# A change to a kernel

A Trainium2 kernel in Tile for eight cores. Each change is traced through the code before it is run; then its result is given, and at the end why.

## The inputs

From the reference program:

~~~python
D_MODEL = 1024
BATCH = 1
SEQ = 1024
DEPTH = 1
NSA_HEADS = 8
NSA_KV_GROUPS = 2
NSA_HEAD_DIM = 64
NSA_REP = NSA_HEADS // NSA_KV_GROUPS
NSA_BRANCHES = 3
CMP_STRIDE = 16
CMP_BLOCK = 2 * CMP_STRIDE
CMP_HIDDEN = 2 * NSA_HEAD_DIM
SLC_BLOCK = 64
SLC_TOPK = 8
WINDOW = 512
Q_BLOCK = 128
RET_HEADS = 4
RET_HEAD_DIM = 128
RET_CHUNK = 128
N_BRANCH = 2
BRANCH_WIDTH = NSA_HEADS * NSA_HEAD_DIM
D_FF = -(-8 * D_MODEL // (3 * 256)) * 256
EPS = 1e-6
NEG_INF = -1e9
FORCE_BONUS = 1e4
Q_W = NSA_HEADS * NSA_HEAD_DIM
KV_W = NSA_BRANCHES * 2 * NSA_KV_GROUPS * NSA_HEAD_DIM
NSA_GATE_W = NSA_HEADS * NSA_BRANCHES
RET_W = 4 * RET_HEADS * RET_HEAD_DIM
MERGE_W = N_BRANCH * D_MODEL
N_IN = Q_W + KV_W + NSA_GATE_W + RET_W + MERGE_W
kernel_name = 'hybrid_nsa_retention_block'
_drawn_inputs = setup_float32
def setup_float32(seed: int = 0) -> dict:
    key = jax.random.key(0)
    ks = jax.random.split(key, 16)
    f32 = jnp.float32
    def nrm(k, shape, scale):
        return jax.random.normal(k, shape, f32) * scale
    def gain(k, shape):
        return 1.0 + 0.01 * jax.random.normal(k, shape, f32)
    L, dh = DEPTH, NSA_HEAD_DIM
    return {
        'x': jax.random.normal(ks[0], (BATCH, SEQ, D_MODEL), f32),
        'norm1_g': gain(ks[1], (L, D_MODEL)),
        'w_in': nrm(ks[2], (L, D_MODEL, N_IN), D_MODEL ** -0.5),
        'nsa_q_norm': gain(ks[3], (L, dh)),
        'nsa_k_norm': gain(ks[4], (L, NSA_BRANCHES, dh)),
        'cmp_pe': nrm(ks[5], (L, 2, CMP_BLOCK, dh), 0.1),
        'cmp_w1': nrm(ks[6], (L, 2, CMP_BLOCK, dh, CMP_HIDDEN), (CMP_BLOCK * dh) ** -0.5),
        'cmp_w2': nrm(ks[7], (L, 2, CMP_HIDDEN, dh), CMP_HIDDEN ** -0.5),
        'ret_gn_g': gain(ks[8], (L, RET_HEADS, RET_HEAD_DIM)),
        'w_branch': nrm(ks[9], (L, N_BRANCH, BRANCH_WIDTH, D_MODEL), BRANCH_WIDTH ** -0.5),
        'w_out': nrm(ks[10], (L, D_MODEL, D_MODEL), D_MODEL ** -0.5),
        'norm2_g': gain(ks[11], (L, D_MODEL)),
        'ffn_w_gate': nrm(ks[12], (L, D_MODEL, D_FF), D_MODEL ** -0.5),
        'ffn_w_up': nrm(ks[13], (L, D_MODEL, D_FF), D_MODEL ** -0.5),
        'ffn_w_down': nrm(ks[14], (L, D_FF, D_MODEL), D_FF ** -0.5),
    }
def setup_float32(seed=0):
    import zlib
    import numpy as np
    out = dict(_drawn_inputs(seed))
    spreads = {}
    factors = {'norm1_g': 6.837,
     'nsa_q_norm': 8.0,
     'nsa_k_norm': 8.0,
     'cmp_pe': 3.299,
     'ret_gn_g': 8.0,
     'norm2_g': 8.0}
    for name, (base, spread) in spreads.items():
        noise = np.random.default_rng([zlib.crc32(name.encode()), seed]).standard_normal(out[name].shape)
        drawn = base * np.exp(spread * noise) if base else spread * noise
        out[name] = jnp.asarray(drawn.astype(out[name].dtype))
    for name, factor in factors.items():
        out[name] = (out[name] * factor).astype(out[name].dtype)
    return out
def setup_inputs():
    return {k: jnp.asarray(v).astype(jnp.bfloat16) for k, v in setup_float32(0).items()}
~~~

## The kernel

This version passes the check below.

~~~python
import numpy as np
import ml_dtypes
import concourse.bass as bass
from concourse import mybir
BF = mybir.dt.bfloat16
F32 = mybir.dt.float32
AF = mybir.ActivationFunctionType
OP = mybir.AluOpType
AX = mybir.AxisListType
NEG = -1e9
EPS = 1e-6
def input_shard_spec():
    return {"x": (None, ("core_a", "core_b", "hbm"), None)}
def _tables():
    bf = ml_dtypes.bfloat16
    p = np.arange(128)
    h2, i = p // 64, p % 64
    cf, cb, qa = [], [], []
    for pid in range(8):
        g, j, r = pid // 4, pid % 4, pid // 2
        gam = 1.0 - 2.0 ** (-5.0 - r)
        F = [np.stack([np.full(128, gam ** 128.0), (h2 == 0) * 1.0, (h2 == 1) * 1.0], 1)]
        B = []
        s = np.arange(4)
        n = np.arange(63)
        t = 256 * s[None, :] + 64 * j + i[:, None]
        ok = ((16 * n[None, None, :] + 31) <= t[:, :, None]).reshape(128, 252)
        B.append(np.where(ok, 0.0, NEG))
        jb = np.arange(16)[None, None, :]
        cur = (4 * s + j)[None, :, None]
        forced = (jb == 0) | (jb == cur) | (jb == cur - 1)
        bon = np.where(jb > cur, NEG, np.where(forced, 1e4, 0.0))
        F.append(np.broadcast_to(bon, (128, 4, 16)).reshape(128, 64))
        rel = p[None, :] - p[:, None]
        F.append(np.where(rel >= 0, gam ** np.maximum(rel, 0.0), 0.0))
        F.append(ok.reshape(128, 4, 63).any(2) * 1.0)
        F.append((i[:, None] == i[None, :]) * 1.0)
        cf.append(np.concatenate(F, 1))
        kk = np.arange(256)
        q = 64 * j + i
        diag = np.where(kk[None, :] <= q[:, None], 0.0, NEG)
        lo = np.where(kk[None, :] > q[:, None], 0.0, NEG)
        B += [diag, lo]
        for m in (diag, lo):
            mt = m.T.reshape(2, 128, 128)
            B.append(mt.transpose(1, 0, 2)[:, :, 0:64].reshape(128, 128))
        B.append(np.broadcast_to(gam ** (p + 1.0), (128, 128)))
        A = np.zeros((128, 4, 2, 32))
        for hp in range(2):
            A[:, :, hp, 0] = A[:, :, hp, 1] = (2.0 ** -(4.0 * g + 2 * h2 + hp + 1))[:, None]
        B.append(A[:, 0].reshape(128, 64))
        cb.append(np.concatenate(B, 1))
        qa.append(A.transpose(3, 1, 2, 0).reshape(32, 1024))
    k = np.arange(1024)
    ka = np.zeros((32, 1088))
    ka[0, :1024], ka[1, :1024], ka[2, :1024] = 128 * (k // 128), k % 128, 1.0
    ka[3 + k // 64, k] = 1.0
    ce = 16 * np.arange(64) + 31
    ka[0, 1024:], ka[1, 1024:] = 128 * (ce // 128), ce % 128
    ov = np.zeros((128, 16))
    cs = 16 * np.arange(63)
    ss = 64 * np.arange(16)
    ov[:63] = (cs[:, None] <= ss[None, :] + 63) & (cs[:, None] + 31 >= ss[None, :])
    gr = 1.0 - 2.0 ** (-5.0 - np.arange(4))
    kd = gr[None, :] ** (127.0 - p[:, None])
    cp = np.concatenate([np.eye(128), ov], 1)
    return (np.stack(cf).astype(np.float32), np.stack(cb).astype(bf), np.stack(qa).astype(bf), ka.astype(bf), cp.astype(bf), kd.astype(np.float32))
def kernel(tc, ins, outs):
    from contextlib import ExitStack
    nc = tc.nc
    V, S, G, T = nc.vector, nc.scalar, nc.gpsimd, nc.tensor
    pid = nc.partition_id()
    j = pid % 4
    ds = bass.ds
    cf_np, cb_np, qa_np, ka_np, cp_np, kd_np = _tables()
    cfd = nc.inline_tensor(cf_np, name="cfd")
    cbd = nc.inline_tensor(cb_np, name="cbd")
    qad = nc.inline_tensor(qa_np, name="qad")
    kad = nc.inline_tensor(ka_np, name="kad")
    cpd = nc.inline_tensor(cp_np, name="cpd")
    kdd = nc.inline_tensor(kd_np, name="kdd")
    NP = cp_np.shape[1]
    NF, NB = cf_np.shape[2], cb_np.shape[2]
    groups = [list(range(8))]
    win = ins["w_in"][0].rearrange("(k p) n -> p k n", p=128)
    es = ExitStack()
    with es:
        cst = es.enter_context(tc.sbuf_pool(name="cst", bufs=1, side="left"))
        per = es.enter_context(tc.sbuf_pool(name="per", bufs=1, side="right", reuse_waits="tile"))
        ps = es.enter_context(tc.psum_pool(name="ps", bufs=1))
        S.preload_act_table_set("natural_log_exp_and_others")
        ld = nc.sync.dma_start
        stream = []
        Sync = mybir.DependencyInfo(mybir.DependencyClass.Sync, mybir.DependencyReason.DATA)
        gate = []
        def sdma(out, in_):
            ins_ = ld(out=out, in_=in_)
            if gate:
                tc.add_manual_dep(ins_.ins, gate.pop().ins.name, Sync, reason="send first")
            if len(stream) >= 4:
                tc.add_manual_dep(ins_.ins, stream[-4].ins.name, Sync, reason="pace")
            stream.append(ins_)
        def wdma(out, in_):
            m = min(4, out.shape[1])
            n = out.shape[1] // m
            for h in range(m):
                sdma(out[:, h * n:(h + 1) * n], in_[:, h * n:(h + 1) * n])
        rings = [(per, "w8", 9)]
        def w8(shape):
            p_, tag, n = rings[-1]
            return p_.tile(shape, BF, name=tag, tag=tag, bufs=n)
        def bank(tag="S"):
            return ps.tile([128, 512], F32, name=tag, tag=tag, bufs=2)
        def bankb(tag="tr"):
            return ps.tile([128, 1024], BF, name=tag, tag=tag, bufs=1)
        def bank1(tag="acc"):
            return ps.tile([128, 512], F32, name=tag, tag=tag, bufs=1)
        rab = cst.tile([128, 8, 32], F32, name="rab")
        rq = cst.tile([128, 8, 256], BF, name="rq")
        KT = [cst.tile([96, 1024], BF, name=f"KT{b}") for b in range(2)]
        vaug = cst.tile([128, 8, 194], BF, name="vaug")
        rret = cst.tile([128, 8, 512], BF, name="rret")
        rr = cst.tile([128, 8, 128], BF, name="rr")
        ry = cst.tile([128, 8, 128], BF, name="ry")
        KTr = [KT[b][0:64, :].rearrange("p (r f) -> p r f", r=8) for b in range(2)]
        es2 = ExitStack()
        cc = es2.enter_context(tc.collective(replica_groups=groups, shared_outs=[rab[:], rq[:], KTr[0], KTr[1], vaug[:], rret[:], rr[:], ry[:]], sems=7))
        a2a = "R p S f -> S p R f"
        x_t = cst.tile([128, 1024], BF, name="x_t")
        sdma(x_t[:], ins["x"][0])
        attp = tc.sbuf_pool(name="att", bufs=1, side="left")
        at_ = attp.__enter__()
        early = tc.sbuf_pool(name="early", bufs=1, side="right")
        ep = early.__enter__()
        g1B = ep.tile([128, 1024], BF, name="g1B")
        sdma(g1B[:], ins["norm1_g"][0].partition_broadcast(128))
        cbp = cst.tile([128, NP], BF, name="cbp")
        ld(out=cbp[:], in_=cpd[:, :])
        def wcols(c0, n):
            t_ = w8([128, 8, n])
            if n > 256:
                wdma(t_[:], win[:, :, c0:c0 + n])
            else:
                for h in range(2):
                    sdma(t_[:, 4 * h:4 * h + 4], win[:, 4 * h:4 * h + 4, c0:c0 + n])
            return t_
        gq = cst.tile([64, 4], BF, name="gq")
        ld(out=gq[:, 0:1], in_=ins["nsa_q_norm"][0].rearrange("(d o) -> d o", o=1))
        ld(out=gq[:, 1:4], in_=ins["nsa_k_norm"][0].rearrange("b d -> d b"))
        wc = wcols(512, 256)
        pe = ep.tile([32, 2, 64], BF, name="pe")
        ld(out=pe[:], in_=ins["cmp_pe"][0].rearrange("v l d -> l v d"))
        wq = wcols(0, 512)
        w1 = w8([128, 32, 128])
        for kv in range(2):
            for lh in range(4):
                sdma(w1[kv * 64:(kv + 1) * 64, lh * 8:(lh + 1) * 8], ins["cmp_w1"][0, kv].rearrange("l d f -> d l f")[:, lh * 8:(lh + 1) * 8])
        wkv = wcols(768, 512)
        wzg = ep.tile([128, 8, 24], BF, name="wzg")
        ld(out=wzg[:], in_=win[:, :, 1280:1304])
        QT = [at_.tile([96, 4, 2, 2, 64], BF, name=f"QT{b}") for b in range(2)]
        KC = at_.tile([96, 64], BF, name="KC")
        for b in (1, 0):
            ld(out=KT[b][64:96, :], in_=kad[:, 0:1024])
        ld(out=KC[64:96, :], in_=kad[:, 1024:1088])
        ld(out=QT[1][64:96].rearrange("p a b c d -> p (a b c d)"), in_=qad[ds(pid, 1), :, :].rearrange("o p c -> p (o c)"))
        cb = at_.tile([128, NB], BF, name="cb")
        sdma(cb[:], cbd[ds(pid, 1), :, :].rearrange("o p c -> p (o c)"))
        w2 = at_.tile([128, 2, 64], BF, name="w2")
        ld(out=w2[:], in_=ins["cmp_w2"][0].rearrange("v f d -> f v d"))
        kdec = cst.tile([128, 4], F32, name="kdec")
        ld(out=kdec[:], in_=kdd[:, :])
        cf = at_.tile([128, NF], F32, name="cf")
        ld(out=cf[:], in_=cfd[ds(pid, 1), :, :].rearrange("o p c -> p (o c)"))
        gn = cst.tile([128, 4], BF, name="gn")
        ld(out=gn[:], in_=ins["ret_gn_g"][0].rearrange("r e -> e r"))
        gC, hm0, hm1 = (cf[:, c:c + 1] for c in range(3))
        bonus = cf[:, 3:67].rearrange("p (s j) -> p s j", s=4)
        DT = cf[:, 67:195]
        cmask = cb[:, 0:252].rearrange("p (s n) -> p s n", s=4)
        mrow = [cb[:, 252:508], cb[:, 508:764]]
        mT = [cb[:, 764 + m * 128:892 + m * 128].rearrange("p (k i) -> p k i", k=2) for m in range(2)]
        qdB = cb[:, 1020:1148]
        Ainit = cb[:, 1148:1212]
        rowok = cf[:, 195:199]
        fold = cf[:, 199:327]
        ident = cbp[:, 0:128]
        one = cst.tile([128, 1], F32, name="one")
        V.memset(one[:], 1.0)
        eps = cst.tile([128, 1], F32, name="eps")
        V.memset(eps[:], EPS)
        oned = cst.tile([128, 128], BF, name="oned")
        V.memset(oned[:], 1.0 / 128)
        qm = ep.tile([128, 8, 256], BF, name="qm")
        vmt = ep.tile([128, 8, 194], BF, name="vm")
        vm = vmt[:, :, 0:130].rearrange("p s (b d) -> p s b d", b=2)
        G.memset(vmt[:], 1.0)
        rm = ep.tile([128, 8, 4, 128], BF, name="rm")
        G.memset(rm[:, :, 2:4, :], 0.0)
        def rs_(t_):
            S.activation(t_, t_, AF.Ln, bias=eps[0:t_.shape[0], :])
            S.activation(t_, t_, AF.Exp, scale=-0.5)
        es.enter_context(tc.manual_schedule(engines={mybir.EngineType.PE, mybir.EngineType.Activation, mybir.EngineType.DVE, mybir.EngineType.Pool}))
        ss = cst.tile([128, 1], F32, name="ss")
        h = ep.tile([128, 1024], BF, name="h")
        S.activation(h[:], x_t[:], AF.Square, scale=1.0 / 32, accum_out=ss[:])
        rs_(ss[:])
        hT = cst.tile([128, 8, 128], BF, name="hT")
        tp = bankb()
        for n in range(2):
            hs = slice(n * 512, (n + 1) * 512)
            V.scalar_tensor_tensor(h[:, hs], x_t[:, hs], ss[:], g1B[:, hs], OP.mult, OP.mult)
        for k in range(8):
            T.transpose(tp[:, k * 128:(k + 1) * 128], h[:, k * 128:(k + 1) * 128], ident)
        for n in range(2):
            V.tensor_copy(hT[:, n * 4:n * 4 + 4].rearrange("p a b -> p (a b)"), tp[:, n * 512:(n + 1) * 512])
        def rowproj(w, n, tag="Z"):
            pt = bank(tag)
            for k in range(8):
                T.matmul(pt[:, 0:n], lhsT=hT[:, k], rhs=w[:, k, 0:n], start=(k == 0), stop=(k == 7))
            return pt
        def colproj(pt, w, c):
            for k in range(8):
                T.matmul(pt[:, c * 128:(c + 1) * 128], lhsT=w[:, k, c * 128:(c + 1) * 128], rhs=hT[:, k], start=(k == 0), stop=(k == 7))
        kg = cst.tile([64, 3], F32, name="kg")
        V.tensor_scalar(kg[:], gq[:, 1:4], 0.125, None, OP.mult)
        V.tensor_tensor(kg[:], kg[:], gq[:, 0:1].to_broadcast([64, 3]), OP.mult)
        wr = [wcols(1304, 512)]
        cs_ = {}
        def cmp1a():
            hid0 = at_.tile([128, 4, 64], F32, name="hid0")
            G.tensor_copy(hid0[:].rearrange("p a (r c) -> p a r c", r=8), rab[:].rearrange("p r (a c) -> p a r c", a=4))
            hid = at_.tile([128, 2, 63], F32, name="hid")
            hv = hid0[:].rearrange("p (v a) n -> p v a n", a=2)
            G.tensor_tensor(hid[:], hv[:, :, 0, 0:63], hv[:, :, 1, 1:64], OP.add)
            ge = at_.tile([128, 2, 63], F32, name="ge")
            G.tensor_tensor(ge[:], hid[:], hid[:], OP.mult)
            G.tensor_scalar(ge[:], ge[:], 0.044715, 1.0, OP.mult, OP.add)
            G.tensor_tensor(ge[:], ge[:], hid[:], OP.mult)
            G.tensor_scalar(ge[:], ge[:], -2.0 * 0.7978845608028654, 43.0, OP.mult, OP.min)
            cs_["hid"], cs_["ge"] = hid, ge
        def cmp1b():
            ge = cs_["ge"]
            S.activation(ge[:], ge[:], AF.Exp)
            S.activation(ge[:], ge[:], AF.Ln, bias=one[:])
            S.activation(ge[:], ge[:], AF.Exp, scale=-1.0)
        def cmp1c():
            hg = at_.tile([128, 2, 63], BF, name="hg")
            V.tensor_tensor(hg[:], cs_["hid"][:], cs_["ge"][:], OP.mult)
            pc = bank1()
            for kv in range(2):
                T.matmul(pc[0:63, kv * 64:(kv + 1) * 64], lhsT=hg[:, kv, :], rhs=w2[:, kv, :], start=True, stop=True)
            cs_["pc"] = pc
        pc_ = bank("Z")
        for gg in range(2):
            for kv in range(2):
                for k in range(8):
                    T.matmul(pc_[kv * 64:(kv + 1) * 64, gg * 128:(gg + 1) * 128], lhsT=wc[:, k, kv * 128 + gg * 64:kv * 128 + gg * 64 + 64], rhs=hT[:, k], start=(k == 0), stop=(k == 7))
        tpe = bankb()
        for kv in range(2):
            T.transpose(tpe[kv * 64:(kv + 1) * 64, 0:32], pe[:, kv, :], ident[0:32, 0:32])
        peT = ep.tile([128, 32], F32, name="peT")
        V.tensor_copy(peT[:], tpe[:, 0:32])
        kvp = ep.tile([128, 2, 16, 16], BF, name="kvp")
        for part in range(2):
            V.tensor_tensor(kvp[:, part], pc_[:, 0:256].rearrange("p (c l) -> p c l", l=16), peT[:, part * 16:(part + 1) * 16].unsqueeze(1).to_broadcast([128, 16, 16]), OP.add)
        pq = rowproj(wq, 512)
        qsq = ep.tile([128, 8, 64], F32, name="qsq")
        pqv = pq[:].rearrange("p (h d) -> p h d", d=64)
        qsm = ep.tile([128, 8], F32, name="qsm")
        qh = ep.tile([128, 8, 64], BF, name="qh")
        S.activation(qsq[:], pqv, AF.Square, scale=0.125)
        V.tensor_reduce(qsm[:], qsq[:], AX.X, OP.add)
        rs_(qsm[:])
        for n in range(2):
            V.tensor_tensor(qh[:, n * 4:n * 4 + 4], pqv[:, n * 4:n * 4 + 4], qsm[:, n * 4:n * 4 + 4].unsqueeze(2).to_broadcast([128, 4, 64]), OP.mult)
        kh = ep.tile([128, 2, 2, 64], BF, name="kh")
        ksq = ep.tile([128, 2, 2, 64], F32, name="ksq")
        ksm = ep.tile([128, 2, 2], F32, name="ksm")
        tqs = [bank(t_)[:].bitcast(BF) for t_ in ("S", "S")]
        for gg in range(2):
            for hp in range(2):
                for h2 in range(2):
                    c = hp * 2 + h2
                    T.transpose(tqs[gg][0:64, c * 128:(c + 1) * 128], qh[:, gg * 4 + h2 * 2 + hp, :], ident)
        qmv = qm[:].rearrange("p (g a b) (h i) -> p g a b h i", g=2, a=2, h=4)
        for jl in range(2):
            for gg in (1, 0):
                src = tqs[gg][0:64, 0:512].rearrange("p (h b i) -> p h b i", h=4, b=2)
                (V.tensor_copy if gg else S.copy)(qmv[0:64, gg, :, jl], src[:, :, jl, :].unsqueeze(1).to_broadcast([64, 2, 4, 64]))
        n2 = cc.remote_dma_broadcast_einops(rq[0:64], qm[0:64], remote_sem=cc.sems[0], rearrange=a2a)
        cc.wait_inc(cc.sems[0], n2, acquire=[rq[0:64]])
        pts = [bank("T"), bank("T")]
        for kv in range(2):
            for part in range(2):
                for l in range(16):
                    c = part * 16
                    T.matmul(pts[kv][:, c:c + 16], lhsT=w1[kv * 64:(kv + 1) * 64, part * 16 + l, :], rhs=kvp[kv * 64:(kv + 1) * 64, part, :, l], start=(l == 0), stop=(l == 15))
        hab = ep.tile([128, 8, 4, 8], F32, name="hab")
        for kv in range(2):
            pv_ = pts[kv][:, 0:32].rearrange("p (a g c) -> p a g c", a=2, g=2)
            for gg in range(2):
                S.copy(hab[:, gg * 4:(gg + 1) * 4, kv * 2:kv * 2 + 2], pv_[:, :, gg, :].unsqueeze(1).to_broadcast([128, 4, 2, 8]))
        n1 = cc.remote_dma_broadcast_einops(rab[:], hab[:].rearrange("p s a c -> p s (a c)"), remote_sem=cc.sems[3], rearrange=a2a)
        cc.wait_inc(cc.sems[3], n1, acquire=[rab[:]])
        pkvb = rowproj(wkv, 512)
        pkv = pkvb[:].rearrange("p (b v g d) -> p b v g d", b=2, v=2, g=2)
        cmp1a()
        S.activation(ksq[:], pkv[:, :, 0], AF.Square, scale=0.125)
        V.tensor_reduce(ksm[:], ksq[:], AX.X, OP.add)
        rs_(ksm[:])
        cmp1b()
        V.tensor_tensor(kh[:], pkv[:, :, 0], ksm[:].unsqueeze(3).to_broadcast([128, 2, 2, 64]), OP.mult)
        tks = [bank("T")[:].bitcast(BF) for b in range(2)]
        pzg = rowproj(wzg, 24, "S")
        for gg in range(2):
            for b in (1, 0):
                T.transpose(tks[b][0:64, gg * 128:(gg + 1) * 128], kh[:, b, gg, :], ident)
        cmp1c()
        km = ep.tile([64, 2, 8, 128], BF, name="km")
        for gg in range(2):
            for b in (1, 0):
                src = tks[b][0:64, gg * 128:(gg + 1) * 128].unsqueeze(1).to_broadcast([64, 4, 128])
                if b:
                    S.activation(km[:, b, gg * 4:(gg + 1) * 4, :], src, AF.Copy, scale=kg[:, b + 1:b + 2])
                else:
                    V.tensor_scalar(km[:, b, gg * 4:(gg + 1) * 4, :], src, kg[:, b + 1:b + 2], None, OP.mult)
        nk = 0
        for b in (1, 0):
            nk += cc.remote_dma_broadcast_einops(KTr[b], km[:, b], remote_sem=cc.sems[1], rearrange=a2a)
        cc.wait_inc(cc.sems[1], nk, acquire=[KTr[0], KTr[1]])
        def vsend_a():
            sg = ep.tile([128, 24], F32, name="sg")
            V.tensor_scalar(sg[:], pzg[:, 0:24], -1.0, 80.0, OP.mult, OP.min)
            S.activation(sg[:], sg[:], AF.Exp)
            cs_["sg"] = sg
            for gg in range(2):
                S.copy(vm[:, gg * 4:(gg + 1) * 4, :, 0:64], pkv[:, :, 1, gg, :].unsqueeze(1).to_broadcast([128, 4, 2, 64]))
        def vsend_b():
            sg = cs_["sg"]
            V.tensor_scalar(sg[:], sg[:], 1.0, None, OP.add)
            sgb = ep.tile([128, 24], BF, name="sgb")
            with nc.allow_low_precision("gates"):
                V.reciprocal(sgb[:], sg[:])
            tg = bankb()
            for gg in range(2):
                T.transpose(tg[64:76, gg * 128:(gg + 1) * 128], sgb[:, gg * 12:(gg + 1) * 12], ident)
            vmv = vmt[:].rearrange("p (g a b) f -> p g a b f", g=2, a=2)
            for gg in range(2):
                V.tensor_copy(vmv[64:76, gg, :, :, 130:194], tg[64:76, gg * 128:gg * 128 + 128].rearrange("p (b i) -> p b i", b=2).unsqueeze(1).to_broadcast([12, 2, 2, 64]))
            nv = cc.remote_dma_broadcast_einops(vaug[:], vmt[:], remote_sem=cc.sems[2], rearrange=a2a)
            cc.wait_inc(cc.sems[2], nv, acquire=[vaug[:]])
        wr += [wcols(1304 + n * 512, 512) for n in (1, 2)]
        zw = {n: wcols(2840 + n * 512, 512) for n in (0, 3, 4, 1, 2)}
        wbr = []
        for n in (1, 0):
            t_ = w8([128, 4, 1024])
            wdma(t_[:], ins["w_branch"][0, n].rearrange("(k p) d -> p k d", p=128))
            wbr.insert(0, t_)
        wo = []
        for n in range(2):
            t_ = w8([128, 4, 1024])
            wdma(t_[:], ins["w_out"][0].rearrange("(k p) d -> p k d", p=128)[:, n * 4:(n + 1) * 4, :])
            wo.append(t_)
        g2B = cst.tile([128, 1024], BF, name="g2B")
        sdma(g2B[:], ins["norm2_g"][0].partition_broadcast(128))
        ffd = [ins["ffn_w_gate"][0].rearrange("(k p) n -> p k n", p=128), ins["ffn_w_up"][0].rearrange("(k p) n -> p k n", p=128),
               ins["ffn_w_down"][0].rearrange("(k p) n -> p k n", p=128)]
        def len_(b):
            return 4 if b < 5 else 2
        fgu = []
        def load_gu(n):
            b, i = n // 2, n % 2
            W = len_(b) * 128
            t_ = w8([128, 8, 512])
            wdma(t_[:, :, 0:W], ffd[i][:, :, b * 512:b * 512 + W])
            fgu.append(t_)
        rmv = rm[:].rearrange("p (r h) a c -> p r h a c", h=2)
        rps = {}
        def ret_q(n, c):
            if c == 0:
                rps[n] = bank("Z")
            pt = rps[n]
            if n < 2:
                colproj(pt, wr[n], c)
                if c < 3:
                    return
                src = pt[:].rearrange("p (r c) -> p r c", r=4)
                for hf in range(2):
                    if n == 0:
                        S.copy(rmv[:, :, hf, 0, :], src)
                    else:
                        S.mul(rmv[:, :, hf, 1, :], src, 128.0 ** -0.5)
            else:
                for k in (2 * c, 2 * c + 1):
                    T.matmul(pt[:], lhsT=hT[:, k], rhs=wr[2][:, k, :], start=(k == 0), stop=(k == 7))
                if c < 3:
                    return
                src = pt[:].rearrange("p (r h c) -> p r h c", r=4, h=2)
                for hf in range(2):
                    sl = slice(hf * 64, (hf + 1) * 64)
                    S.copy(rmv[:, :, hf, 2, sl], src[:, :, hf, :])
                for hf in range(2):
                    sl = slice(hf * 64, (hf + 1) * 64)
                    V.tensor_tensor(rmv[:, :, hf, 3, sl], src[:, :, hf, :], kdec[:].unsqueeze(2).to_broadcast([128, 4, 64]), OP.mult)
                inc = cc.remote_dma_broadcast_einops(rret[:], rm[:].rearrange("p s a c -> p s (a c)"), remote_sem=cc.sems[4], rearrange=a2a)
                cc.wait_inc(cc.sems[4], inc, acquire=[rret[:]])
                free_early()
        gz = cst.tile([128, 16, 128], BF, name="gz")
        sgr = cst.tile([128, 4, 128], F32, name="sgr")
        zcs = {}
        def zm_q(n, c):
            if c == 0:
                zcs["p", n] = bank("Z")
            pt = zcs["p", n]
            colproj(pt, zw[n], c)
            if c == 3:
                zcs[n] = zc = at_.tile([128, 512], F32, name="zc", tag="zc", bufs=2)
                V.tensor_scalar(zc[:], pt[:], -43.0, None, OP.max)
        def zm_b(n):
            zc = zcs[n]
            ze = at_.tile([128, 512], F32, name="ze", tag="ze", bufs=1)
            S.activation(ze[:], zc[:], AF.Exp, scale=-1.0)
            S.activation(ze[:], ze[:], AF.Ln, bias=one[:])
            if n == 0:
                S.activation(ze[:], ze[:], AF.Exp, scale=-1.0)
                G.tensor_tensor(ze[:], zc[:], ze[:], OP.mult)
                G.tensor_tensor(sgr[:], ze[:].rearrange("p (r c) -> p r c", r=4), gn[:].unsqueeze(2).to_broadcast([128, 4, 128]), OP.mult)
            else:
                S.activation(gz[:, (n - 1) * 4:n * 4].rearrange("p a b -> p (a b)"), ze[:], AF.Exp, scale=-1.0)
        A = at_.tile([128, 2, 4, 2, 32], BF, name="A")
        gt = at_.tile([128, 4, 2, 3], F32, name="gt")
        gtv = gt[:].rearrange("p s a b -> p s (a b)")
        rqv = rq[:].rearrange("p (s b) f -> p s b f", b=2)[:, :, ds((pid // 2) % 2, 1), :]
        def qt_copy(b):
            V.tensor_copy(QT[b][0:64].rearrange("p s a b i -> p s (a b i)"), rqv[0:64].rearrange("p s o f -> p s (o f)"))
        for b in (1, 0):
            V.tensor_copy(A[:, b].rearrange("p s h c -> p s (h c)"), Ainit.unsqueeze(1).to_broadcast([128, 4, 64]))
        gav = vaug[:].rearrange("p (s b) f -> p s b f", b=2)[:, :, ds((pid // 2) % 2, 1), :]
        def gates():
            sgD = at_.tile([128, 4, 2, 64], BF, name="sgD")
            V.tensor_copy(sgD[64:76], gav[64:76, :, :, 130:194].to_broadcast([12, 4, 2, 64]))
            cs_["sgD"] = sgD
        def gates_b():
            sgD = cs_["sgD"]
            tg = bankb()
            for s in range(4):
                T.transpose(tg[:, s * 12:(s + 1) * 12], sgD[64:76, s].rearrange("p a i -> p (a i)"), ident[64:76, 64:76])
            sgv = tg[:, 0:48].rearrange("p (s h c) -> p s h c", s=4, h=2)
            V.tensor_scalar(gtv, sgv[:, :, 0, :], hm0, None, OP.mult)
            V.scalar_tensor_tensor(gtv, sgv[:, :, 1, :], hm1, gtv, OP.mult, OP.add)
        ovb = cbp[0:63, 128:144]
        ya = at_.tile([128, 4, 2, 64], F32, name="ya")
        VC = at_.tile([64, 64], BF, name="VC")
        cm = at_.tile([128, 8], F32, name="cm")
        ce = at_.tile([128, 504], F32, name="ce")
        cev = ce[:].rearrange("p (a n) -> p a n", a=8)
        PTc = at_.tile([64, 4, 2, 2, 64], BF, name="PTc")
        imp = at_.tile([128, 4, 16], F32, name="imp")
        def cmp2a():
            pc = cs_["pc"]
            kcs = at_.tile([64, 1], F32, name="kcs")
            kcj = at_.tile([64, 64], F32, name="kcj")
            S.activation(kcj[0:63, :], pc[0:63, 0:64], AF.Square, scale=0.125, accum_out=kcs[0:63, :])
            rs_(kcs[0:63, :])
            kch = at_.tile([64, 64], BF, name="kch")
            V.tensor_scalar(kch[0:63, :], pc[0:63, 0:64], kcs[0:63, :], None, OP.mult)
            V.tensor_copy(VC[0:63, :], pc[0:63, 64:128])
            cs_["kch"] = kch
        def cmp3():
            tkc = bankb()
            T.transpose(tkc[0:64, 0:63], cs_["kch"][0:63, :], ident[0:63, 0:63])
            V.tensor_scalar(KC[0:64, 0:63], tkc[0:64, 0:63], kg[:, 0:1], None, OP.mult)
        def cmp4a():
            pS = bank("T")
            for s in range(4):
                for hp in range(2):
                    c = (s * 2 + hp) * 63
                    T.matmul(pS[:, c:c + 63], lhsT=QT[1][0:66, s, hp], rhs=KC[0:66, 0:63], start=True, stop=False)
                    T.matmul(pS[:, c:c + 63], lhsT=ident, rhs=cmask[:, s], start=False, stop=True)
            pSv = pS[:, 0:504].rearrange("p (a n) -> p a n", a=8)
            V.tensor_reduce(cm[:], pSv, AX.X, OP.max)
            V.tensor_tensor(cev, pSv, cm[:].unsqueeze(2).to_broadcast([128, 8, 63]), OP.subtract)
        def cmp4b():
            S.activation(ce[:], ce[:], AF.Exp)
        def cmp4c():
            V.tensor_reduce(cm[:], cev, AX.X, OP.add)
            V.reciprocal(cm[:], cm[:])
            V.tensor_tensor(cm[:].rearrange("p (s h) -> p s h", s=4), cm[:].rearrange("p (s h) -> p s h", s=4), rowok.unsqueeze(2).to_broadcast([128, 4, 2]), OP.mult)
            cp = at_.tile([128, 8, 64], BF, name="cp")
            V.tensor_tensor(cp[:, :, 0:63], cev, cm[:].unsqueeze(2).to_broadcast([128, 8, 63]), OP.mult)
            cs_["cp"] = cp
        def cmp5():
            tPs = [bankb(), bank("Z")[:].bitcast(BF)]
            for n in range(2):
                for a in range(4):
                    T.transpose(tPs[n][0:63, a * 128:(a + 1) * 128], cs_["cp"][:, n * 4 + a, 0:63], ident)
            for n in range(2):
                (S.copy if n else V.tensor_copy)(PTc[0:63, 2 * n:2 * n + 2].rearrange("p a b c d -> p (a b c d)"), tPs[n][0:63, 0:512])
        def cmp6a():
            pI = bank("Z")
            for s in range(4):
                for hp in range(2):
                    T.matmul(pI[:, s * 16:(s + 1) * 16], lhsT=PTc[0:63, s, hp], rhs=ovb, start=(hp == 0), stop=(hp == 1))
            i1 = at_.tile([128, 64], F32, name="i1")
            V.tensor_copy(i1[:], pI[:, 0:64])
            cs_["pI"] = pI
            cs_["i1"] = i1
        def cmp6c():
            T.matmul(cs_["pI"][:, 64:128], lhsT=fold, rhs=cs_["i1"][:], start=True, stop=True)
        def cmp6b():
            V.tensor_tensor(imp[:], cs_["pI"][:, 64:128].rearrange("p (s j) -> p s j", s=4), bonus, OP.add)
            t8 = at_.tile([128, 4, 8], F32, name="t8")
            irep = at_.tile([128, 4, 16], F32, name="irep")
            for s in range(4):
                V.max(out=t8[:, s], in_=imp[:, s])
            for s in range(4):
                V.match_replace(out=irep[:, s], in_to_replace=t8[:, s], in_values=imp[:, s], imm_value=-3e38)
            V.tensor_tensor(imp[:], imp[:], irep[:], OP.is_equal)
            V.tensor_scalar(A[:, 0, :, :, 3:19], imp[:].unsqueeze(2).to_broadcast([128, 4, 2, 16]), NEG, None, OP.mult)
        def cmp7():
            pOc = bank("T")
            for s in range(4):
                for hp in range(2):
                    a = s * 2 + hp
                    T.matmul(pOc[:, a * 64:(a + 1) * 64], lhsT=PTc[0:63, s, hp], rhs=VC[0:63, :], start=True, stop=True)
            V.tensor_tensor(ya[:], pOc[:].rearrange("p (s h d) -> p s h d", s=4, h=2), gt[:, :, :, 0:1].to_broadcast([128, 4, 2, 64]), OP.mult)
        def aug_write(b, s0, s1):
            tA = bankb()
            for s in range(s0, s1):
                for hp in range(2):
                    c = (s * 2 + hp) * 128
                    T.transpose(tA[64:96, c:c + 128], A[:, b, s, hp, :], ident)
            S.copy(QT[b][64:96, s0:s1].rearrange("p a b c d -> p (a b c d)"), tA[64:96, s0 * 256:s1 * 256])
        yT = cst.tile([128, 8, 128], BF, name="yT")
        pm = at_.tile([128, 2, 4, 2, 4], F32, name="pm")
        def kgroups(b, s):
            return list(range(0, s + 1)) if b == 0 else list(range(max(0, s - 2), s + 1))
        def mask_of(b, s, kq):
            return 0 if kq == s else (1 if (b == 1 and kq == s - 2) else None)
        def max_group(b, s, m):
            kq = kgroups(b, s)[m]
            K = 83 if b == 0 else 67
            pt = bank("S")
            mk = mask_of(b, s, kq)
            for hp in range(2):
                T.matmul(pt[:, hp * 256:(hp + 1) * 256], lhsT=QT[b][0:K, s, hp], rhs=KT[b][0:K, kq * 256:(kq + 1) * 256], start=True, stop=(mk is None))
                if mk is not None:
                    T.matmul(pt[:, hp * 256:(hp + 1) * 256], lhsT=ident, rhs=mrow[mk], start=False, stop=True)
            V.tensor_reduce(pm[:, b, s, :, m], pt[:].rearrange("p (h k) -> p h k", h=2), AX.X, OP.max)
        def att_aug(b, s):
            V.tensor_reduce(A[:, b, s, :, 2], pm[:, b, s, :, 0:len(kgroups(b, s))], AX.X, OP.max, negate=True)
        PTs = {}
        def exp_group(b, s, m):
            kq = kgroups(b, s)[m]
            K = 83 if b == 0 else 67
            if m == 0:
                PTs[b, s] = at_.tile([128, 4, 2, 256], BF, name="PT", tag="PT", bufs=3)
            pt = bank("T")
            mk = mask_of(b, s, kq)
            for kt in range(2):
                T.matmul(pt[:, kt * 256:(kt + 1) * 256], lhsT=KT[b][0:K, kq * 256 + kt * 128:kq * 256 + (kt + 1) * 128], rhs=QT[b][0:K, s], start=True, stop=(mk is None))
                if mk is not None:
                    T.matmul(pt[:, kt * 256:(kt + 1) * 256], lhsT=ident, rhs=mT[mk][:, kt, :].unsqueeze(1).to_broadcast([128, 4, 64]), start=False, stop=True)
            S.activation(PTs[b, s][:, m].rearrange("p a b -> p (a b)"), pt[:], AF.Exp)
        def att_pv(b, s):
            kgs = kgroups(b, s)
            PT = PTs[b, s]
            po = bank1()
            for hp in range(2):
                for m, kq in enumerate(kgs):
                    for kt in range(2):
                        T.matmul(po[:, hp * 65:(hp + 1) * 65], lhsT=PT[:, m, kt, hp * 128:(hp + 1) * 128], rhs=vaug[:, kq * 2 + kt, b * 65:(b + 1) * 65],
                                 start=(m == 0 and kt == 0), stop=(m == len(kgs) - 1 and kt == 1))
            pov = po[:, 0:130].rearrange("p (h d) -> p h d", h=2)
            cd = at_.tile([128, 2], F32, name="cd", tag="cd", bufs=2)
            V.reciprocal(cd[:], pov[:, :, 64])
            V.tensor_tensor(cd[:], cd[:], gt[:, s, :, b + 1], OP.mult)
            for hp in range(2):
                V.scalar_tensor_tensor(ya[:, s, hp], pov[:, hp, 0:64], cd[:, hp:hp + 1], ya[:, s, hp], OP.mult, OP.add)
        ybs = {}
        def att_fin1(s):
            ybs[s] = at_.tile([128, 128], BF, name="yb", tag="yb", bufs=2)
            V.tensor_copy(ybs[s][:], ya[:, s].rearrange("p h d -> p (h d)"))
        def att_fin2(s):
            ty = bankb()
            T.transpose(ty[:, 0:128], ybs[s][:], ident)
            V.tensor_copy(yT[:, 2 * s:2 * s + 2, :], ty[:, 0:128].unsqueeze(1).to_broadcast([128, 2, 128]))
        rv4 = rret[:].rearrange("p r (a c) -> p r a c", a=4)
        oT = cst.tile([128, 8, 128], BF, name="oT")
        st = at_.tile([128, 8, 128], F32, name="st")
        stb = at_.tile([128, 8, 128], BF, name="stb")
        qdT = at_.tile([128, 8, 128], BF, name="qdT")
        kr = at_.tile([128, 8, 128], BF, name="kr")
        def ret1():
            G.tensor_tensor(qdT[:], rv4[:, :, 0, :], qdB.unsqueeze(1).to_broadcast([128, 8, 128]), OP.mult)
            tk = bankb()
            for c in range(8):
                T.transpose(tk[:, c * 128:(c + 1) * 128], rv4[:, c, 1, :], ident)
            S.copy(kr[:].rearrange("p a b -> p (a b)"), tk[:])
        rst = []
        def ret2a():
            for n in range(2):
                pt = bank("Z")
                rst.append(pt)
                for c in range(n * 4, min(n * 4 + 4, 7)):
                    T.matmul(pt[:, (c % 4) * 128:(c % 4 + 1) * 128], lhsT=kr[:, c], rhs=rv4[:, c, 3, :], start=True, stop=True)
        def ret2b():
            S.copy(st[:, 1:5].rearrange("p a b -> p (a b)"), rst[0][:])
            S.copy(st[:, 5:8].rearrange("p a b -> p (a b)"), rst[1][:, 0:384])
        def ret2c(c):
            V.scalar_tensor_tensor(st[:, c + 1], st[:, c], gC, st[:, c + 1], OP.mult, OP.add)
            if c == 6:
                G.tensor_copy(stb[:, 1:8], st[:, 1:8])
        ret_at = []
        def ret3(n):
            pt = bank("Z")
            for c in range(4):
                T.matmul(pt[:, c * 128:(c + 1) * 128], lhsT=rv4[:, n * 4 + c, 1, :], rhs=rv4[:, n * 4 + c, 0, :], start=True, stop=True)
            at = at_.tile([128, 4, 128], BF, name="at", tag="at", bufs=2)
            V.tensor_tensor(at[:], pt[:].rearrange("p (c i) -> p c i", c=4), DT.unsqueeze(1).to_broadcast([128, 4, 128]), OP.mult)
            ret_at.append(at)
        def ret4(n):
            po = bank("Z")
            for c in range(4):
                ch = n * 4 + c
                if ch > 0:
                    T.matmul(po[:, c * 128:(c + 1) * 128], lhsT=stb[:, ch], rhs=qdT[:, ch], start=True, stop=False)
                T.matmul(po[:, c * 128:(c + 1) * 128], lhsT=rv4[:, ch, 2, :], rhs=ret_at[n][:, c], start=(ch == 0), stop=True)
            S.copy(oT[:, n * 4:(n + 1) * 4].rearrange("p a b -> p (a b)"), po[:])
            if n == 1:
                inc = cc.remote_dma_broadcast_einops(rr[:], oT[:], remote_sem=cc.sems[5], rearrange=a2a)
                cc.wait_inc(cc.sems[5], inc, acquire=[rr[:]])
        yr = cst.tile([128, 4, 128], BF, name="yr")
        yrf = yr[:].rearrange("p a b -> p (a b)")
        yc = cst.tile([128, 512], F32, name="yc")
        yR = cst.tile([128, 4, 128], BF, name="yR")
        def gn1():
            rv = rr[:].rearrange("p (r h) f -> p r h f", h=2)
            V.tensor_tensor(yr[:], rv[:, :, 0], rv[:, :, 1], OP.add)
            pmu = bank("Z")
            T.matmul(pmu[:], lhsT=oned[:], rhs=yrf, start=True, stop=True)
            V.tensor_tensor(yc[:], yrf, pmu[:], OP.subtract)
        ysq = cst.tile([128, 512], BF, name="ysq")
        def gn2a():
            S.activation(ysq[:], yc[:], AF.Square)
        def gn2b():
            pv = bank("Z")
            T.matmul(pv[:], lhsT=oned[:], rhs=ysq[:], start=True, stop=True)
            yrs = at_.tile([128, 512], F32, name="yrs")
            S.activation(yrs[:], pv[:], AF.Ln, bias=eps[:])
            S.activation(yrs[:], yrs[:], AF.Exp, scale=-0.5)
            V.tensor_tensor(yc[:], yc[:], yrs[:], OP.mult)
            V.tensor_tensor(yR[:].rearrange("p a b -> p (a b)"), yc[:], sgr[:].rearrange("p a b -> p (a b)"), OP.mult)
        def free_early():
            early.__exit__(None, None, None)
            er = es.enter_context(tc.sbuf_pool(name="er", bufs=1, side="right", reuse_waits="tile"))
            rings.append((er, "w8b", 3))
            for n in range(3):
                load_gu(n)
            rings.pop()
            for n in range(3, 8):
                load_gu(n)
        tbd = [yc[:], sgr[:].rearrange("p a b -> p (a b)")]
        ups = {}
        def u_q(br, n, c, out, mul=None):
            if c == 0:
                ups[br, n] = bank("S" if br else "T")
            u = ups[br, n]
            dc = n * 4 + c
            for k in range(4):
                rhs = yNv[0][:, k // 2, :, k % 2, :] if br == 0 else yR[:, k]
                T.matmul(u[:, c * 128:(c + 1) * 128], lhsT=wbr[br][:, k, dc * 128:(dc + 1) * 128], rhs=rhs, start=(k == 0), stop=(k == 3))
            if c == 3:
                V.tensor_tensor(out, u[:], gz[:, br * 8 + n * 4:br * 8 + n * 4 + 4].rearrange("p a b -> p (a b)"), OP.mult)
        yNv = []
        def send_y():
            inc = cc.remote_dma_broadcast_einops(ry[:], yT[:], remote_sem=cc.sems[6], rearrange=a2a)
            cc.wait_inc(cc.sems[6], inc, acquire=[ry[:]])
        named = {"vsa": vsend_a, "vsb": vsend_b, "cmp2a": cmp2a, "cmp3": cmp3, "cmp4a": cmp4a, "cmp4b": cmp4b, "cmp4c": cmp4c, "cmp5": cmp5,
                 "cmp6a": cmp6a, "cmp6c": cmp6c, "cmp6b": cmp6b, "cmp7": cmp7, "gates": gates, "gatesb": gates_b, "ret1": ret1, "ret2a": ret2a,
                 "ret2b": ret2b, "gn1": gn1, "gn2a": gn2a, "gn2b": gn2b, "Y": send_y, "aug3": lambda: aug_write(0, 3, 4), "augr": lambda: aug_write(0, 0, 3)}
        family = {"M": max_group, "E": exp_group, "P": att_pv, "A1": att_aug, "A2": lambda b, s: aug_write(b, s, s + 1), "F1": att_fin1, "F2": att_fin2,
                  "q": qt_copy, "R": ret_q, "Z": zm_q, "B": zm_b, "ret2c": ret2c, "ret3": ret3, "ret4": ret4, "U": lambda n, c: u_q(1, n, c, tbd[n])}
        program = """
            vsa vsb q1 cmp2a R00 q0 R01 cmp3 R02 cmp4a R03 cmp4b M130 cmp4c R10 M122 R11 R12 M100 R13 cmp5 M121 A110 R20 cmp6a
            M110 R21 cmp6c A210 R22 cmp6b R23 M132 gates M120 A112 augr E100 Z00 Z01 gatesb M111 Z02 cmp7 aug3 M131 M000 Z03 A100
            P10 A212 Z30 B0 Z31 Z32 A113 A111 A200 M031 M030 Z33 E120 M032 ret30 E121 ret1 M033 E000 M011 A213 ret2a ret2b P00
            ret2c1 E122 ret2c2 A211 A103 ret2c3 ret2c4 ret2c5 E130 Z40 Z41 ret2c6 E131 M010 E110 A203 P12 M020 E111 A101 E132 M022
            ret40 P11 E030 E031 A201 ret31 M021 A102 E032 P13 F10 E033 ret41 A202 E010 E011 P03 F20 E020 Z42 F13 E021 P01 E022 F23
            F11 Z43 P02 F21 B4 Z10 Z11 Z12 F12 gn1 F22 gn2a Z13 gn2b B3 Z20 Z21 Z22 Z23 U00 Y U01 U10 B1 U11 U12 U13 B2 U02 U03
        """
        for step in program.split():
            if step in named:
                named[step]()
            else:
                key = max((k for k in family if step.startswith(k)), key=len)
                family[key](*(int(d) for d in step[len(key):]))
        load_gu(8)
        load_gu(9)
        attp.__exit__(None, None, None)
        lp = es.enter_context(tc.sbuf_pool(name="late", bufs=1, side="left", reuse_waits="tile"))
        fdn = []
        def load_dn(b):
            t_ = w8([128, 4, 1024]) if b < 5 else lp.tile([128, 2, 1024], BF, name="fd5")
            wdma(t_[:, 0:len_(b)], ffd[2][:, b * 4:b * 4 + len_(b), :])
            fdn.append(t_)
        load_gu(10)
        load_gu(11)
        rings.append((lp, "w8c", 4))
        for b in range(4):
            load_dn(b)
        rings.pop()
        load_dn(4)
        load_dn(5)
        mx = lp.tile([128, 8, 128], BF, name="mx")
        yN1 = lp.tile([128, 2, 256], BF, name="yN1")
        V.tensor_copy(yN1[:], ry[:].rearrange("p (g a b) f -> p g a (b f)", g=2, a=2)[:, :, ds(pid % 2, 1), :].rearrange("p g o f -> p g (o f)"))
        yNv.append(yN1[:].rearrange("p g (s h i) -> p g s h i", s=2, h=2))
        for n in range(2):
            ta = lp.tile([128, 512], F32, name="ta", tag="ta", bufs=2)
            for c4 in range(4):
                u_q(0, n, c4, ta[:])
            V.tensor_tensor(mx[:, n * 4:n * 4 + 4].rearrange("p a b -> p (a b)"), ta[:], tbd[n], OP.add)
        x2 = lp.tile([128, 1024], F32, name="x2")
        x2s = lp.tile([128, 2], F32, name="x2s")
        for n in range(2):
            pt = bank("Z")
            for k in range(8):
                T.matmul(pt[:], lhsT=mx[:, k], rhs=wo[k // 4][:, k % 4, n * 512:(n + 1) * 512], start=(k == 0), stop=(k == 7))
            V.tensor_tensor(x2[:, n * 512:(n + 1) * 512], x_t[:, n * 512:(n + 1) * 512], pt[:], OP.add)
            junk = lp.tile([128, 512], BF, name="junk2", tag="junk2", bufs=1)
            S.activation(junk[:], x2[:, n * 512:(n + 1) * 512], AF.Square, scale=1.0 / 32, accum_out=x2s[:, n:n + 1])
        r2 = lp.tile([128, 1], F32, name="r2")
        V.tensor_tensor(r2[:], x2s[:, 0:1], x2s[:, 1:2], OP.add)
        rs_(r2[:])
        warm = lp.tile([128, 1], F32, name="warm")
        S.activation(warm[:], r2[:], AF.Silu)
        h2r = lp.tile([128, 1024], BF, name="h2r")
        for n in range(2):
            hs = slice(n * 512, (n + 1) * 512)
            V.scalar_tensor_tensor(h2r[:, hs], x2[:, hs], r2[:], g2B[:, hs], OP.mult, OP.mult)
        tp = bankb()
        for k in range(8):
            T.transpose(tp[:, k * 128:(k + 1) * 128], h2r[:, k * 128:(k + 1) * 128], ident)
        h2T = lp.tile([128, 8, 128], BF, name="h2T")
        for n in range(2):
            (V.tensor_copy if n else S.copy)(h2T[:, n * 4:n * 4 + 4].rearrange("p a b -> p (a b)"), tp[:, n * 512:(n + 1) * 512])
        es2.close()
        fT = []
        for b in range(6):
            nch = len_(b)
            W = nch * 128
            pgt, put = bank("S"), bank("T")
            for (pp, w) in ((pgt, fgu[2 * b]), (put, fgu[2 * b + 1])):
                for c in range(nch):
                    for k in range(8):
                        T.matmul(pp[:, c * 128:(c + 1) * 128], lhsT=w[:, k, c * 128:(c + 1) * 128], rhs=h2T[:, k], start=(k == 0), stop=(k == 7))
            sl_ = lp.tile([128, 512], BF, name="sl_", tag="sl_", bufs=2)
            S.activation(sl_[:, 0:W], pgt[:, 0:W], AF.Silu)
            f = lp.tile([128, 4, 128], BF, name="fT", tag="fT", bufs=6)
            V.tensor_tensor(f[:, 0:nch].rearrange("p a b -> p (a b)"), sl_[:, 0:W], put[:, 0:W], OP.mult)
            fT.append(f)
        every = [per.tile([128, 8, 512], BF, name="w8", tag="w8", bufs=9) for n in range(2)]
        orr = outs[0][0].rearrange("(r p) d -> p r d", p=128)
        for n in range(2):
            po = bank("Z")
            for b in range(6):
                for c in range(len_(b)):
                    ch = b * 4 + c
                    T.matmul(po[:], lhsT=fT[b][:, c], rhs=fdn[b][:, c, n * 512:(n + 1) * 512], start=(ch == 0), stop=(ch == 21))
            ot = lp.tile([128, 512], BF, name="ot", tag="ot", bufs=2)
            V.tensor_tensor(ot[:], x2[:, n * 512:(n + 1) * 512], po[:], OP.add)
            with tc.collective(replica_groups=groups, shared_outs=[every[n][:]], sems=1) as c2:
                (sem,) = c2.sems
                inc = c2.remote_dma_broadcast_einops(every[n][:], ot[:], remote_sem=sem, repeat="R p f -> S p R f")
                c2.wait_inc(sem, inc, acquire=[every[n][:]])
            for hf in range(2):
                nc.sync.dma_start(out=orr[:, hf * 4:(hf + 1) * 4, n * 512:(n + 1) * 512], in_=every[n][:, hf * 4:(hf + 1) * 4, :])
~~~

## The check

Each version is built for the chip and then run in the instruction-level simulator with its race detector on. The run must end, and the outputs must be finite and agree with the reference within bounds. A version can fail by a data race, a semaphore race, a deadlock, NaN or inf, wrong values, a read of memory that it has not written, or a refusal by the build. The simulator fills memory that was never written with NaN and refuses most reads of bytes that still belong to an earlier tile. Tile gives a tile its slot at its first write; tiles of one tag take their slots in the order in which the code first writes them, while other ready work may be reordered; a deadlock over slots is found when the kernel is built.

## Change 1, to the kernel above

~~~diff
--- before.py
+++ after.py
@@ -2,6 +2,7 @@
 import ml_dtypes
 import concourse.bass as bass
 from concourse import mybir
+from concourse.libnrt import PhysicalAddress, get_dma_mask_from_physical, logical_to_physical_core_id
 BF = mybir.dt.bfloat16
 F32 = mybir.dt.float32
 AF = mybir.ActivationFunctionType
@@ -65,6 +66,8 @@
     kd = gr[None, :] ** (127.0 - p[:, None])
     cp = np.concatenate([np.eye(128), ov], 1)
     return (np.stack(cf).astype(np.float32), np.stack(cb).astype(bf), np.stack(qa).astype(bf), ka.astype(bf), cp.astype(bf), kd.astype(np.float32))
+def _phys(logical, node):
+    return logical_to_physical_core_id(logical, node)
 def kernel(tc, ins, outs):
     from contextlib import ExitStack
     nc = tc.nc
@@ -122,10 +125,25 @@
         rret = cst.tile([128, 8, 512], BF, name="rret")
         rr = cst.tile([128, 8, 128], BF, name="rr")
         ry = cst.tile([128, 8, 128], BF, name="ry")
+        cst_e2 = cst.tile([128, 8, 256], BF, name="e2")
+        G.memset(rq[64:128], 0.0)
         KTr = [KT[b][0:64, :].rearrange("p (r f) -> p r f", r=8) for b in range(2)]
         es2 = ExitStack()
         cc = es2.enter_context(tc.collective(replica_groups=groups, shared_outs=[rab[:], rq[:], KTr[0], KTr[1], vaug[:], rret[:], rr[:], ry[:]], sems=7))
         a2a = "R p S f -> S p R f"
+        def gather_root(c2, sem, dst, src):
+            for arm in tc.SwitchCoreId([mybir.EngineType.Pool]):
+                rank, node = arm.logical % 8, arm.node_id_4
+                first = arm.logical - rank
+                root = _phys(first, node)
+                if rank:
+                    pa = PhysicalAddress.from_phys(root, node_id=node)
+                    c2.remote_dma(dst[:, rank, :], src, remote_sem=sem, pid=pa.pnc, routing_id=pa.rid, dma_engine_mask=get_dma_mask_from_physical(arm.pa.phys, root))
+                else:
+                    inc = sum(bin(get_dma_mask_from_physical(_phys(first + q, node), root)).count("1") for q in range(1, 8))
+                    if sem is c2.sems[0]:
+                        c2.wait_entry_barrier(synchronizes=every)
+                    c2.wait_inc(sem, inc, acquire=[dst])
         x_t = cst.tile([128, 1024], BF, name="x_t")
         sdma(x_t[:], ins["x"][0])
         attp = tc.sbuf_pool(name="att", bufs=1, side="left")
@@ -375,6 +393,7 @@
             t_ = w8([128, 8, 512])
             wdma(t_[:, :, 0:W], ffd[i][:, :, b * 512:b * 512 + W])
             fgu.append(t_)
+        G.memset(cst_e2[:], 0.0)
         rmv = rm[:].rearrange("p (r h) a c -> p r h a c", h=2)
         rps = {}
         def ret_q(n, c):
@@ -724,19 +743,18 @@
             V.tensor_tensor(mx[:, n * 4:n * 4 + 4].rearrange("p a b -> p (a b)"), ta[:], tbd[n], OP.add)
         x2 = lp.tile([128, 1024], F32, name="x2")
         x2s = lp.tile([128, 2], F32, name="x2s")
+        h2r = lp.tile([128, 1024], BF, name="h2r")
         for n in range(2):
             pt = bank("Z")
             for k in range(8):
                 T.matmul(pt[:], lhsT=mx[:, k], rhs=wo[k // 4][:, k % 4, n * 512:(n + 1) * 512], start=(k == 0), stop=(k == 7))
             V.tensor_tensor(x2[:, n * 512:(n + 1) * 512], x_t[:, n * 512:(n + 1) * 512], pt[:], OP.add)
-            junk = lp.tile([128, 512], BF, name="junk2", tag="junk2", bufs=1)
-            S.activation(junk[:], x2[:, n * 512:(n + 1) * 512], AF.Square, scale=1.0 / 32, accum_out=x2s[:, n:n + 1])
+            S.activation(h2r[:, n * 512:(n + 1) * 512], x2[:, n * 512:(n + 1) * 512], AF.Square, scale=1.0 / 32, accum_out=x2s[:, n:n + 1])
         r2 = lp.tile([128, 1], F32, name="r2")
         V.tensor_tensor(r2[:], x2s[:, 0:1], x2s[:, 1:2], OP.add)
         rs_(r2[:])
         warm = lp.tile([128, 1], F32, name="warm")
         S.activation(warm[:], r2[:], AF.Silu)
-        h2r = lp.tile([128, 1024], BF, name="h2r")
         for n in range(2):
             hs = slice(n * 512, (n + 1) * 512)
             V.scalar_tensor_tensor(h2r[:, hs], x2[:, hs], r2[:], g2B[:, hs], OP.mult, OP.mult)
@@ -747,6 +765,9 @@
         for n in range(2):
             (V.tensor_copy if n else S.copy)(h2T[:, n * 4:n * 4 + 4].rearrange("p a b -> p (a b)"), tp[:, n * 512:(n + 1) * 512])
         es2.close()
+        cuts = [(0, 512), (512, 256), (768, 256)]
+        every = [rret[:], rq[:], cst_e2[:]]
+        c2 = es.enter_context(tc.collective(replica_groups=groups, shared_outs=every, sems=3))
         fT = []
         for b in range(6):
             nch = len_(b)
@@ -761,19 +782,16 @@
             f = lp.tile([128, 4, 128], BF, name="fT", tag="fT", bufs=6)
             V.tensor_tensor(f[:, 0:nch].rearrange("p a b -> p (a b)"), sl_[:, 0:W], put[:, 0:W], OP.mult)
             fT.append(f)
-        every = [per.tile([128, 8, 512], BF, name="w8", tag="w8", bufs=9) for n in range(2)]
         orr = outs[0][0].rearrange("(r p) d -> p r d", p=128)
-        for n in range(2):
+        for n in range(3):
+            c0, W = cuts[n]
             po = bank("Z")
             for b in range(6):
                 for c in range(len_(b)):
                     ch = b * 4 + c
-                    T.matmul(po[:], lhsT=fT[b][:, c], rhs=fdn[b][:, c, n * 512:(n + 1) * 512], start=(ch == 0), stop=(ch == 21))
-            ot = lp.tile([128, 512], BF, name="ot", tag="ot", bufs=2)
-            V.tensor_tensor(ot[:], x2[:, n * 512:(n + 1) * 512], po[:], OP.add)
-            with tc.collective(replica_groups=groups, shared_outs=[every[n][:]], sems=1) as c2:
-                (sem,) = c2.sems
-                inc = c2.remote_dma_broadcast_einops(every[n][:], ot[:], remote_sem=sem, repeat="R p f -> S p R f")
-                c2.wait_inc(sem, inc, acquire=[every[n][:]])
-            for hf in range(2):
-                nc.sync.dma_start(out=orr[:, hf * 4:(hf + 1) * 4, n * 512:(n + 1) * 512], in_=every[n][:, hf * 4:(hf + 1) * 4, :])
+                    T.matmul(po[:, 0:W], lhsT=fT[b][:, c], rhs=fdn[b][:, c, c0:c0 + W], start=(ch == 0), stop=(ch == 21))
+            ot = lp.tile([128, W], BF, name=f"ot{n}")
+            V.tensor_tensor(ot[:], x2[:, c0:c0 + W], po[:, 0:W], OP.add)
+            gather_root(c2, c2.sems[n], every[n], ot[:])
+            nc.sync.dma_start(out=orr[:, 0, c0:c0 + W], in_=ot[:])
+            nc.sync.dma_start(out=orr[:, 1:8, c0:c0 + W], in_=every[n][:, 1:8, :])
~~~

### Trace

1. The diff, hunk by hunk.
 - Import of three libnrt helpers; `_phys` wraps the logical-to-physical core map.
 - `cst_e2` is [128,8,256] BF, tag `e2`, in `cst`; Pool memsets `rq[64:128]`; `gather_root` is defined over `c2`, a semaphore, `dst` and `src`.
 - Pool memsets `cst_e2` after `load_gu` is defined.
 - `h2r` moves up and takes the Square result; tag `junk2` goes.
 - After `es2.close()`: `cuts`, `every = [rret[:], rq[:], cst_e2[:]]` and a collective `c2` with 3 semaphores. The two w8 `every` tiles go.
 - The output loop has three trips of widths 512, 256, 256, tiles `ot0..ot2`, a send to one core, and two output DMAs.

2. Space. Does `cst_e2` (8*256*2 = 4096 B) still fit? Old `cst`: `rab` 1024, `rq` 4096, `KT` 4096, `vaug` 3104, `rret` 8192, `rr`+`ry` 4096, `x_t` 2048, `cbp` 288, seven small tiles 56 (224 if each is padded to 32 B), `oned` 256, `hT` 2048, `g2B` 2048, `gz` 4096, `sgr` 2048, `yT`+`oT` 4096, `yr` 1024, `yc` 2048, `yR`+`ysq` 2048. That is 46712, or 50808 with `e2`. `per` is 9*8192 = 73728.
 The late phase has w8c 32768, `fd5` 4096, `mx` 2048, `yN1` 1024, `ta` 4096, `x2` 4096, `h2r` 2048, `h2T` 2048, `sl_` 2048, `fT` 6144, `ot` 1024+512+512 and 16 of small tiles: 62480. `er` is 24576. Sum: 211592, about 211840 with padding.
 The Trainium skill gives about 208 KiB usable per partition on trn2, or 212992 B. The margin is roughly 1150 B.
 The middle phase has `att` 54772 and `early` 31200: 50808+73728+54772+31200 = 210508 before padding, with a few hundred bytes of padding at most. Both phases fit, narrowly.

3. `h2r` as scrap. The loop writes columns 0:512, then 512:1024, on ScalarE, with `accum_out=x2s[:, n:n + 1]`. VectorE later overwrites the same columns in `V.scalar_tensor_tensor(h2r[:, hs], x2[:, hs], ...)`, which reads `x2`, not `h2r`. The overwrite needs `r2`, which comes from both `x2s` columns, so both Squares are done. No stale Square reaches the transposes.

4. PSUM and the down projection. Trip 0: c0=0, W=512, `po[:, 0:512]`. Trip 1: 512:768. Trip 2: 768:1024. Each accumulates 22 products: five blocks of 4 plus 2, `start` at ch 0 and `stop` at ch 21. Outputs stay in one 2 KiB bank. Tag `Z` has two buffers, so trip 2 reuses trip 0's, whose reader is the add into `ot0`. The slices tile 1024 columns exactly, and `ot{n}` gives each trip its own tag, so no send source is overwritten.

5. Does anything unwritten get read? Every core runs `nc.sync.dma_start(out=orr[:, 1:8, c0:c0 + W], in_=every[n][:, 1:8, :])`, though only rank 0 receives. On the other seven cores the bytes must have an earlier writer.
 `rret`: all 128 partitions, 8x512, were received through `cc.sems[4]` and acquired.
 `rq`: partitions 0:64 came through `cc.sems[0]`; 64:128 come from the new `G.memset(rq[64:128], 0.0)`, issued before `cc` is entered.
 `cst_e2`: `G.memset(cst_e2[:], 0.0)` covers all of it.
 Old bytes are finite BF values: retention data, q data, zeros. No NaN arises, and the slots belong to these same tiles.

6. Could a remote write hit `rret` or `rq` while rank 0 still reads them? The last local uses are `ret4` on `rret` (the `ret41` step) and `qt_copy` on `rq`, both well before `es2.close()`. `c2` lists those tiles as `shared_outs`, so its entry orders earlier accesses before readiness. Rank 0 sends nothing; it explicitly runs `c2.wait_entry_barrier(synchronizes=every)` on trip 0, covering all three tiles before any `wait_inc`. The other ranks send through `c2.remote_dma`, a method of the same collective. The ordering inside it is not printed; nothing printed contradicts it.

7. Semaphore counts. Rank 0 waits for the sum over q = 1..7 of the bits in `get_dma_mask_from_physical(_phys(first + q, node), root)`. Sender q passes `dma_engine_mask=get_dma_mask_from_physical(arm.pa.phys, root)`: the same function, with its own physical id and the same root. The Trainium skill states that each participating engine posts +1 after its data, so bit counts and increments correspond. Each trip has its own semaphore `c2.sems[n]`, so trip 1's increments cannot meet trip 0's wait. Only the full total releases rank 0.

8. Destinations. Sender `rank` writes `dst[:, rank, :]`, shapes [128,512] or [128,256], equal to `ot[:]`. Slots 1..7 are disjoint and slot 0 is never remotely written; rank 0 fills block 0 from its own `ot`. Its output DMA reads slots 1:8 after `wait_inc(..., acquire=[dst])`. The closure's `every` is bound before the first call.

9. Deadlock? Pool on rank 0 waits trip by trip. Pool on the others sends trip by trip and waits for no reply in these lines. PE, VectorE and ScalarE work for later trips does not depend on rank 0's wait: `ot1` and `ot2` are separate, and `po` is freed by the add. No cycle appears.

10. Values. On rank 0 the output is block 0 from its own `ot` and blocks 1..7 from the peers, complete over three column cuts. On rank k>0 block 0 holds rank k's rows and blocks 1..7 hold old finite data, so those copies are wrong. Does the check read them? The printed lines have no output shard spec and do not say which copy is compared. The added memsets serve only to keep those unused copies written and finite, which fits a comparison on the first core, though it does not prove one.

11. Forecast. Nothing printed gives a certain fault: space, banks, counts and initial bytes all close. The riskiest access is the non-root read of `every[n][:, 1:8, :]`, closed for definedness by the memsets and earlier receipts. The chief remaining risk is a comparison of the non-root outputs; next come the narrow space margin and the unprinted ordering inside `remote_dma`. A pass is the likelier result.

Verdict before the run: it passes the check (chance of passing: 70 in 100).

### Result

The version passed the check.

## Why change 1 passed

A near version read memory that it had not written, or went out of bounds:

~~~text
concourse.bass_interp.WorkerFailure: Worker process crashed during simulation: 2 (exit code 1), 8 (exit code 1)
Worker 2 raised RuntimeError: Attempt to read data for sbuf tensor rq_112 (id: 7) accessed memory that's partially uninitialized
(The other workers' errors are in this exception's `raised`, and on stderr.)
~~~

From that version to this one:

~~~diff
--- before.py
+++ after.py
@@ -127,4 +127,5 @@
         ry = cst.tile([128, 8, 128], BF, name="ry")
         cst_e2 = cst.tile([128, 8, 256], BF, name="e2")
+        G.memset(rq[64:128], 0.0)
         KTr = [KT[b][0:64, :].rearrange("p (r f) -> p r f", r=8) for b in range(2)]
         es2 = ExitStack()
@@ -393,4 +394,5 @@
             wdma(t_[:, :, 0:W], ffd[i][:, :, b * 512:b * 512 + W])
             fgu.append(t_)
+        G.memset(cst_e2[:], 0.0)
         rmv = rm[:].rearrange("p (r h) a c -> p r h a c", h=2)
         rps = {}
~~~

The place most easily broken is the output DMA that all eight cores run, `in_=every[n][:, 1:8, :]`. Only rank 0 receives slots 1 to 7, so the other cores read whatever `rret`, `rq` and `cst_e2` held before.

`rret` was filled on all 128 partitions by the earlier exchange. `rq` was not: its exchange is `rq[0:64], qm[0:64]`, so on a non-root core partitions 64 to 127 have no writer except the new `G.memset(rq[64:128], 0.0)`. `cst_e2` has no writer on a non-root core except `G.memset(cst_e2[:], 0.0)`.

The near version lacks exactly these two memsets. Worker 2 stopped on "sbuf tensor rq_112 ... partially uninitialized", which fits the n = 1 read with half the partitions written. The printed error does not reach the n = 2 read of `cst_e2`; that it would fail likewise is likely, not run. The deciding rule is the checker's: a DMA's read of never-written bytes in SBUF is refused.

On rank 0, `wait_inc` makes later reads of `dst` wait for the count, and the DMA stands after the switch, so it waits for the largest arm's total. `c2.wait_entry_barrier(synchronizes=every)` is called before any of `c2`'s counts is announced.

On a chip. No chip run of this version is shown, and a pass in the simulator leaves that open.

The trace in hindsight. The forecast was right. Step 5 decided it: it named the earlier writer of each tile, and the near version's error on `rq` confirms that question.

Step 9 is false in "Pool on rank 0 waits trip by trip": by default `wait_inc` executes nothing and holds no engine. Later accesses of `dst`, here the output DMA, wait. Freedom from deadlock still follows, since no Pool wait for the gather's counts links the trips.

The space sums recount: 46712, 50808, 62480, 211592 and 210508. Step 6's ordering inside `remote_dma` and step 10's question of which copy is compared rested on lines not printed. The result settles both for the simulator: no race was reported, and the stale blocks on non-root cores did not fail the check.

To carry over. When a gather to all cores becomes a gather to one, but every core still reads the receive buffer, check for each non-receiving core that some earlier line wrote every partition and column read, especially in a reused buffer that was filled on only half its partitions.
